# A change to a kernel

A Trainium2 kernel in Tile. Each change is traced through the code before it is run; then its result is given, and at the end why.

## The inputs

From the reference program:

~~~python
D_MODEL = 2048
BATCH = 1
SEQ = 256
DEPTH = 1
CTX_LEN = 256
GRID_W = 64
Q_BLOCK = 128
ROPE_THETA = 10000.0
EPS = 1e-6
ADA_CHUNKS = 6
A_HEADS = 16
A_KV_HEADS = 4
A_HEAD_DIM = 128
B_HEADS = 8
B_HEAD_DIM = 64
B_V_DIM = 2 * B_HEAD_DIM
A_Q = A_HEADS * A_HEAD_DIM
A_KV = A_KV_HEADS * A_HEAD_DIM
B_QK = B_HEADS * 2 * B_HEAD_DIM
B_V = B_HEADS * B_V_DIM
KV_WIDTH = 2 * A_KV + B_QK + B_V
IN_WIDTH = KV_WIDTH + A_Q + B_QK + 2 * D_MODEL
D_FF = -(-8 * D_MODEL // (3 * 256)) * 256
kernel_name = "hybrid_gqa_diffattn_prefix_dit_block"
_drawn_inputs = setup_inputs
def setup_inputs(seed: int = 0) -> dict:
    key = jax.random.key(seed)
    ks = jax.random.split(key, 24)
    f32 = jnp.float32
    L = DEPTH
    def w(k, shape, fan_in, s=1.0):
        return jax.random.normal(k, shape, f32) * (s * fan_in ** -0.5)
    def gain(k, shape):
        return 1.0 + 0.05 * jax.random.normal(k, shape, f32)
    return {
        'x': jax.random.normal(ks[0], (BATCH, SEQ, D_MODEL), f32),
        'c': jax.random.normal(ks[1], (BATCH, D_MODEL), f32),
        'ctx': jax.random.normal(ks[2], (BATCH, CTX_LEN, D_MODEL), f32),
        'c_ctx': jax.random.normal(ks[3], (D_MODEL,), f32),
        'w_ada': w(ks[4], (L, D_MODEL, ADA_CHUNKS * D_MODEL), D_MODEL, 0.5),
        'b_ada': 0.02 * jax.random.normal(ks[5], (L, ADA_CHUNKS * D_MODEL), f32),
        'norm1_g': gain(ks[6], (L, D_MODEL)),
        'w_in': w(ks[7], (L, D_MODEL, IN_WIDTH), D_MODEL),
        'q_norm_a': gain(ks[8], (L, A_HEAD_DIM)),
        'k_norm_a': gain(ks[9], (L, A_HEAD_DIM)),
        'q_norm_b': gain(ks[10], (L, B_HEAD_DIM)),
        'k_norm_b': gain(ks[11], (L, B_HEAD_DIM)),
        'lam_q1': 0.1 * jax.random.normal(ks[12], (L, B_HEAD_DIM), f32),
        'lam_k1': 0.1 * jax.random.normal(ks[13], (L, B_HEAD_DIM), f32),
        'lam_q2': 0.1 * jax.random.normal(ks[14], (L, B_HEAD_DIM), f32),
        'lam_k2': 0.1 * jax.random.normal(ks[15], (L, B_HEAD_DIM), f32),
        'subln_g': gain(ks[16], (L, B_V_DIM)),
        'w_br_a': w(ks[17], (L, A_Q, D_MODEL), A_Q),
        'w_br_b': w(ks[18], (L, B_V, D_MODEL), B_V),
        'w_out': w(ks[19], (L, D_MODEL, D_MODEL), D_MODEL),
        'norm2_g': gain(ks[20], (L, D_MODEL)),
        'w_ff_gate': w(ks[21], (L, D_MODEL, D_FF), D_MODEL),
        'w_ff_up': w(ks[22], (L, D_MODEL, D_FF), D_MODEL),
        'w_ff_down': w(ks[23], (L, D_FF, D_MODEL), D_FF),
    }
def setup_inputs(seed=0):
    import zlib
    import numpy as np
    out = dict(_drawn_inputs(seed))
    spreads = {}
    factors = {'norm1_g': 8.0,
     'q_norm_a': 8.0,
     'k_norm_a': 8.0,
     'q_norm_b': 8.0,
     'k_norm_b': 8.0,
     'lam_q1': 8.0,
     'lam_k1': 4.166,
     'lam_q2': 64.0,
     'lam_k2': 8.0,
     'subln_g': 7.505,
     'norm2_g': 3.681}
    for name, (base, spread) in spreads.items():
        noise = np.random.default_rng([zlib.crc32(name.encode()), seed]).standard_normal(out[name].shape)
        drawn = base * np.exp(spread * noise) if base else spread * noise
        out[name] = __import__('jax').numpy.asarray(drawn.astype(out[name].dtype))
    for name, factor in factors.items():
        out[name] = (out[name] * factor).astype(out[name].dtype)
    return out
~~~

## The kernel

This version passes the check below. Parts that the changes do not touch are left out, as marked.

~~~python
import math
from contextlib import ExitStack
import numpy as np
import concourse.bass as bass
import concourse.tile as tile
from concourse import mybir
from concourse._compat import with_exitstack
from concourse.masks import make_identity
F32 = mybir.dt.float32
F32R = mybir.dt.float32r
AF = mybir.ActivationFunctionType
ALU = mybir.AluOpType
AX = mybir.AxisListType
P = 128
D = 2048
NKT = D // P
SEQ = 256
CTX = 256
GRID_W = 64
ROPE_THETA = 10000.0
EPS = 1e-6
AH, AKV, AD = 16, 4, 128
BH, BD, BV = 8, 64, 128
KVW = 3072
QA0 = KVW
QB0 = KVW + 2048
GA0 = KVW + 3072
GB0 = GA0 + 2048
DFF = 5632
LAM_INIT = 0.8 - 0.6 * math.exp(-0.3 * 0)
CG = 512
WK = 2
WRAW = 8
BIG = 15
WHI = 3
WLO = 3
TURN = 3
BK = 1000
ROWS = 3
@with_exitstack
def hybrid_block(ctx: ExitStack, tc: tile.TileContext, t: dict, out: bass.AP):
    nc = tc.nc
    big = ctx.enter_context(tc.tile_pool(name="big", bufs=BIG))
    wp = ctx.enter_context(tc.tile_pool(name="wp", bufs=3))
    tab = ctx.enter_context(tc.tile_pool(name="tab", bufs=1))
    scr = ctx.enter_context(tc.tile_pool(name="scr", bufs=2))
    sm = ctx.enter_context(tc.tile_pool(name="sm", bufs=4))
    dram = ctx.enter_context(tc.tile_pool(name="dram", bufs=1, space=bass.MemoryType.DRAM))
    psum = ctx.enter_context(tc.tile_pool(name="psum", bufs=2, space=bass.MemoryType.PSUM))
    def big_tile(name, dt=F32):
        return big.tile([P, 2048], dt, tag="big", name=name)
    def mm_ps(name="mm"):
        return psum.tile([P, CG], F32, tag="mm", bufs=4, name=name)
    def tp_ps(name="tp"):
        return psum.tile([P, CG], F32, tag="tp", bufs=2, name=name)
    def s_ps(name="s"):
        return psum.tile([P, CG], F32, tag="s", bufs=2, name=name)
    def scratch(name, n=CG, dt=F32, tag="scr", bufs=3):
        return scr.tile([P, n], dt, tag=tag, bufs=bufs, name=name)
    def small(name, n):
        return sm.tile([P, n], F32, tag=f"sm{n}", name=name)
    ident = tab.tile([P, P], F32, name="ident")
    make_identity(nc, ident)
    neghalf = tab.tile([P, 8], F32, name="neghalf")
    nc.gpsimd.memset(neghalf, -0.5)
    ones = tab.tile([P, 32], F32, name="ones")
    nc.gpsimd.memset(ones, 1.0)
    cst = scratch("cst", CG, tag="sq", bufs=2).rearrange("p (k m) -> p k m", m=32)
    nc.gpsimd.memset(cst, 0.0)
    cin = scratch("cin", P)
    nc.sync.dma_start(out=cin[0:16, :], in_=t["c"].rearrange("b (k p) -> (b k) p", p=P))
    nc.sync.dma_start(out=cin[16:32, :], in_=t["c_ctx"].rearrange("(k p) -> k p", p=P))
    tok_in = [big_tile(f"tok{q}").rearrange("p (i c) -> p i c", i=4) for q in range(4)]
    def load_tokens(src, i0):
        for q in range(4):
            nc.sync.dma_start(out=tok_in[q][:, i0:i0 + 2, :],
                              in_=src[0, :, q * CG:(q + 1) * CG].rearrange("(i p) c -> p i c", p=P))
    load_tokens(t["x"], 2)
    vec = scratch("vec", P)[0:64, :]
    nc.sync.dma_start(out=vec[0:32, :], in_=t["b_ada"][:, 0:2 * D].rearrange("l (k p) -> (l k) p", p=P))
    nc.sync.dma_start(out=vec[32:48, :], in_=t["norm1_g"].rearrange("l (k p) -> (l k) p", p=P))
    nc.sync.dma_start(out=vec[48:64, :], in_=t["norm2_g"].rearrange("l (k p) -> (l k) p", p=P))
# ... lines 83 to 90 left out
    sc = tab.tile([P, 2, NKT], F32, name="sc")
# ... lines 92 to 95 left out
    vt = tab.tile([P, 64], F32, name="vt")
    nc.vector.tensor_copy(out=vt, in_=vps[:, 0:64])
    bada = vt[:, 0:32]
    g1 = vt[:, 32:48]
    g2 = vt[:, 48:64]
    last_pow = []
    def rstd_of(ss, n, dim, name):
        r = small(name, n)
        nc.vector.tensor_scalar(out=r, in0=ss, scalar1=1.0 / dim, scalar2=EPS, op0=ALU.mult, op1=ALU.add)
        last_pow.append(nc.gpsimd.tensor_tensor(out=r, in0=r, in1=neghalf[:, 0:n], op=ALU.pow))
        return r
# ... lines 107 to 122 left out
    def small_loads():
        def to_all(dst, nm):
            nc.gpsimd.dma_start(out=dst, in_=t[nm].partition_broadcast(P).rearrange("p l d -> p (l d)"))
        lamv = scratch("lamv", 4 * BD, tag="p", bufs=4).rearrange("p (i c) -> p i c", i=4)
        for i, nm in enumerate(("lam_q1", "lam_q2", "lam_k1", "lam_k2")):
            to_all(lamv[:, i, :], nm)
        gsub = tab.tile([P, BV], F32, name="gsub")
        to_all(gsub, "subln_g")
        gains, cosin = {}, {}
        for br, hd, tag in (("a", AD, "sq"), ("b", BD, "nr")):
            cosin[br] = scratch("cs", 2 * hd, tag="p", bufs=4).rearrange("p (i w c) -> p i w c", i=2, w=2)
            nc.gpsimd.dma_start(out=cosin[br], in_=t[f"rope_{br}"].rearrange("(i p) w c -> p i w c", p=P))
            gains["k" + br] = tab.tile([P, hd], F32, name=f"g_k{br}") if br == "a" else scratch("gk", hd, tag="on", bufs=1)
# ... lines 136 to 140 left out
    neglam = tab.tile([P, 1], F32, name="neglam")
    def tables():
        for br, hd in (("a", AD), ("b", BD)):
            half = hd // 2
            for qk in ("q", "k"):
                g, tb = gains[qk + br], tab.tile([P, 2, 2, hd], F32, name=f"rp_{qk}{br}")
                for i in range(2):
                    for w in range(2):
                        for h in range(2):
                            nc.gpsimd.tensor_tensor(out=tb[:, i, w, h * half:(h + 1) * half], in0=cosin[br][:, i, w, :],
                                                    in1=g[:, h * half:(h + 1) * half], op=ALU.mult)
                rope[qk + br] = tb
        nc.vector.tensor_scalar(out=gsub, in0=gsub, scalar1=1.0 - LAM_INIT, scalar2=None, op0=ALU.mult)
        nc.vector.tensor_tensor(out=lamv[:, 0:2, :], in0=lamv[:, 0:2, :], in1=lamv[:, 2:4, :], op=ALU.mult)
        lam = small("lam", 2)
        nc.vector.tensor_reduce(out=lam, in_=lamv[:, 0:2, :], axis=AX.X, op=ALU.add)
        nc.scalar.activation(out=lam, in_=lam, func=AF.Exp)
        nc.vector.tensor_tensor(out=neglam, in0=lam[:, 1:2], in1=lam[:, 0:1], op=ALU.subtract)
        nc.vector.tensor_scalar(out=neglam, in0=neglam, scalar1=-LAM_INIT, scalar2=None, op0=ALU.add)
    def load_w(src, r0, c0, nk=WK):
        raw = wp.tile([P, WK, CG], F32, tag="wraw", bufs=WRAW, name="wraw")
        nc.sync.dma_start(out=raw[:, 0:nk], in_=src[r0:r0 + nk * P, c0:c0 + CG].rearrange("(k p) c -> p k c", p=P))
        hi = wp.tile([P, WK, CG], F32R, tag="whi", bufs=WHI, name="whi")
        lo = wp.tile([P, WK, CG], F32R, tag="wlo", bufs=WLO, name="wlo")
        nc.scalar.copy(out=hi[:, 0:nk], in_=raw[:, 0:nk])
        nc.vector.tensor_tensor(out=lo[:, 0:nk], in0=raw[:, 0:nk], in1=hi[:, 0:nk].bitcast(F32), op=ALU.subtract)
        return hi, lo
    def mm3(ps, ah, al, wh, wl, first, last):
        nc.tensor.matmul(ps, lhsT=ah, rhs=wh, start=first, stop=False)
        nc.tensor.matmul(ps, lhsT=ah, rhs=wl, start=False, stop=False)
        nc.tensor.matmul(ps, lhsT=al, rhs=wh, start=False, stop=last)
    def split(hi, lo, src):
        nc.scalar.copy(out=hi, in_=src)
        nc.vector.tensor_tensor(out=lo, in0=src, in1=hi.bitcast(F32), op=ALU.subtract)
    class Parts:
        def __init__(self, name, nkt):
            self.name, self.nkt, self.tiles = name, nkt, {}
        def tile4(self, g):
            if g not in self.tiles:
                self.tiles[g] = big_tile(f"{self.name}{g}", F32R).rearrange("p (h k c) -> p h k c", h=2, c=SEQ)
            return self.tiles[g]
        def at(self, kt, c0=0, n=SEQ):
            v = self.tile4(kt // 4)
            return v[:, 0, kt % 4, c0:c0 + n], v[:, 1, kt % 4, c0:c0 + n]
        def four(self, g, c0=0, n=SEQ):
            v = self.tile4(g)
            return v[:, 0, :, c0:c0 + n], v[:, 1, :, c0:c0 + n]
    w_in = t["w_in"][0]
    w_ada = t["w_ada"][0]
    xT = Parts("xT", NKT)
    acc = {}
    for nm, n in (("ka", 1), ("va", 1), ("kb", 2), ("vb", 2)):
        acc[nm] = [big_tile(f"{nm}{i}") for i in range(n)]
    kv_of = [("ka", 0), ("va", 0), ("kb", 0), ("kb", 1), ("vb", 0), ("vb", 1)]
    def ada_cond(k0, nk):
        ncol = nk * P
        kk = 2 * CG // ncol
        mod = []
        for part in range(2):
            aps = s_ps("ada")
            for q in range(0, NKT, kk):
                wt = wp.tile([P, 2 * CG], F32, tag="wraw", bufs=WRAW, name="wada").rearrange("p (k c) -> p k c", c=ncol)
                nc.sync.dma_start(
                    out=wt, in_=w_ada[q * P:(q + kk) * P, part * D + k0 * P: part * D + k0 * P + ncol].rearrange("(k p) c -> p k c", p=P))
                for j in range(kk):
                    g = (q + j) % 4
                    nc.tensor.matmul(aps[32 * g:32 * g + 32, 0:ncol], lhsT=cst[:, q + j, :], rhs=wt[:, j, :],
                                     start=(q + j < 4), stop=(q + j >= NKT - 4))
                if q + kk == NKT:
                    asb = scratch("asb")
                    nc.scalar.copy(out=asb[:, 0:ncol], in_=aps[:, 0:ncol])
                    atp = tp_ps("atp")
                    for j in range(nk):
                        nc.tensor.transpose(out=atp[:, j * P:(j + 1) * P], in_=asb[:, j * P:(j + 1) * P], identity=ident)
                    m = small(f"mod{part}", 8)
                    mv = m[:, 0:2 * nk].rearrange("p (j w) -> p j w", w=2)
                    nc.vector.tensor_reduce(
                        out=mv, in_=atp[:, 0:ncol].rearrange("p (j g m) -> p j m g", g=4, m=32)[:, :, 0:2, :],
                        axis=AX.X, op=ALU.add)
                    nc.vector.tensor_tensor(out=mv, in0=mv,
                                            in1=bada[:, part * NKT + k0: part * NKT + k0 + nk].unsqueeze(2).to_broadcast([P, nk, 2]), op=ALU.add)
                    mod.append(mv)
                yield None
        shift, scale = mod
        nc.vector.scalar_tensor_tensor(out=scale, in0=scale, scalar=1.0,
                                       in1=g1[:, k0:k0 + nk].unsqueeze(2).to_broadcast([P, nk, 2]), op0=ALU.add, op1=ALU.mult)
        cond_of[k0] = (shift, scale)
    def ada_cond_by_rows(k0, nk):
        ncol = nk * P
        kk = CG // ncol
        both = big_tile("asum")
        sums = [both[:, w * 1024:w * 1024 + 2 * ncol] for w in range(2)]
        for q in range(0, NKT, kk):
            wt = wp.tile([P, 2 * CG], F32, tag="wraw", bufs=WRAW, name="wada").rearrange("p (k c) -> p k c", k=kk)
            for j in range(kk):
                nc.sync.dma_start(out=wt[:, j].rearrange("p (a d) -> p a d", a=2),
                                  in_=w_ada[(q + j) * P:(q + j + 1) * P, :].rearrange("p (a d) -> p a d", d=D)[:, 0:2, k0 * P:k0 * P + ncol])
            for j in range(kk):
                kt = q + j
                w, f0, f1 = wt[:, j], sc[:, 0, kt:kt + 1], sc[:, 1, kt:kt + 1]
                if kt == 0:
                    nc.vector.tensor_scalar(out=sums[0], in0=w, scalar1=f0, scalar2=None, op0=ALU.mult)
                    nc.scalar.mul(out=sums[1], in_=w, mul=f1)
                else:
                    nc.vector.scalar_tensor_tensor(out=sums[0], in0=w, scalar=f0, in1=sums[0], op0=ALU.mult, op1=ALU.add)
                    nc.scalar.mul(out=w, in_=w, mul=f1)
                    nc.gpsimd.tensor_tensor(out=sums[1], in0=w, in1=sums[1], op=ALU.add)
            yield None
        aps = s_ps("ada")
        for part in range(2):
            for w in range(2):
                g = 2 * part + w
                nc.tensor.matmul(aps[32 * g:32 * g + 32, 0:ncol], lhsT=ones, rhs=sums[w][:, part * ncol:(part + 1) * ncol], start=True, stop=True)
        asb = scratch("asb")
        nc.scalar.copy(out=asb[:, 0:ncol], in_=aps[:, 0:ncol])
        yield None
        atp = tp_ps("atp")
        for j in range(nk):
            nc.tensor.transpose(out=atp[:, j * P:(j + 1) * P], in_=asb[:, j * P:(j + 1) * P], identity=ident)
        mod = []
        for part in range(2):
            mv = small(f"mod{part}", 8)[:, 0:2 * nk].rearrange("p (j w) -> p j w", w=2)
            nc.vector.tensor_tensor(
                out=mv, in0=atp[:, 0:ncol].rearrange("p (j g m) -> p j g m", g=4, m=32)[:, :, 2 * part:2 * part + 2, 0],
                in1=bada[:, part * NKT + k0: part * NKT + k0 + nk].unsqueeze(2).to_broadcast([P, nk, 2]), op=ALU.add)
            mod.append(mv)
        shift, scale = mod
        nc.vector.scalar_tensor_tensor(out=scale, in0=scale, scalar=1.0,
                                       in1=g1[:, k0:k0 + nk].unsqueeze(2).to_broadcast([P, nk, 2]), op0=ALU.add, op1=ALU.mult)
        cond_of[k0] = (shift, scale)
        yield None
    cond_of = {}
    cT_of = {}
    def modulated(k0, nk):
        shift, scale = cond_of[k0]
        cT = big_tile("cT", F32R).rearrange("p (h k c) -> p h k c", h=2, c=CTX)
        cT_of[k0] = cT
        for w in range(2):
            for j in range(0, nk, 2):
                tp = tp_ps("xtp")
                hx = scratch("hx")
                m = min(2, nk - j)
                for jj in range(m):
                    kt = k0 + j + jj
                    for i in range(2):
                        c0 = (2 * jj + i) * P
                        nc.tensor.transpose(out=tp[:, c0:c0 + P], identity=ident,
                                            in_=tok_in[kt // 4][:, i + 2 - 2 * w, (kt % 4) * P:(kt % 4 + 1) * P])
                    sl = slice(jj * SEQ, (jj + 1) * SEQ)
                    s_c, b_c = scale[:, j + jj, w:w + 1], shift[:, j + jj, w:w + 1]
                    if jj == 0:
                        nc.vector.tensor_scalar(out=hx[:, sl], in0=tp[:, sl], scalar1=s_c, scalar2=b_c, op0=ALU.mult, op1=ALU.add)
                    else:
                        nc.scalar.activation(out=hx[:, sl], in_=tp[:, sl], func=AF.Identity, scale=s_c, bias=b_c)
                kt = k0 + j
                v, k = (xT.tile4(kt // 4), kt % 4) if w == 0 else (cT, j)
                split(v[:, 0, k:k + m, :], v[:, 1, k:k + m, :], hx[:, 0:m * SEQ].rearrange("p (k c) -> p k c", k=m))
                yield None
    banks = [0]
    def kv_group(si, k0, nk, cg, ws=()):
        nm, idx = kv_of[cg]
        cT = cT_of[k0]
        toks = (2, 3, 0, 1)
        ps = {}
        for tok in toks:
            banks[0] += 1
            ps[tok] = s_ps("mm_s") if banks[0] % BK == 0 else mm_ps()
        order = [(j, tok) for j in range(nk) for tok in toks]
        if ws:
            order.sort(key=lambda e: e[1] < 2)
        wt = {i: w for i, w in enumerate(ws)}
        for n, (j, tok) in enumerate(order):
            if j // WK not in wt:
                wt[j // WK] = load_w(w_in, (k0 + j) * P, cg * CG, min(WK, nk))
            wh, wl = wt[j // WK]
            if tok >= 2:
                ah, al = xT.at(k0 + j, (tok - 2) * P, P)
            else:
                ah, al = cT[:, 0, j, tok * P:(tok + 1) * P], cT[:, 1, j, tok * P:(tok + 1) * P]
            mm3(ps[tok], ah, al, wh[:, j % WK], wl[:, j % WK], j == 0, j == nk - 1)
            if (n + 1) % (2 * nk if ws else 8) == 0 and n + 1 < len(order):
                yield None
        for tok in toks:
            dst = acc[nm][idx][:, tok * CG:(tok + 1) * CG]
            if si == 0:
                nc.scalar.copy(out=dst, in_=ps[tok])
            else:
                nc.vector.tensor_tensor(out=dst, in0=ps[tok], in1=dst, op=ALU.add)
        yield None
    def ada_sum(chunk):
        a = big_tile(f"ada{chunk}")
        nc.gpsimd.memset(a, 0.0)
        nc.gpsimd.dma_start(out=a[0:1, :], in_=t["b_ada"][:, chunk * D:(chunk + 1) * D])
        return a
    def ada_pieces(a, chunk):
        for kt, hf in [(kt, hf) for kt in range(NKT) for hf in range(2)]:
            wt = wp.tile([P, 1024], F32, tag="wraw", bufs=WRAW, name="wada2")
            nc.sync.dma_start(out=wt, in_=w_ada[kt * P:(kt + 1) * P, chunk * D + hf * 1024: chunk * D + (hf + 1) * 1024])
            nc.vector.scalar_tensor_tensor(out=a[:, hf * 1024:(hf + 1) * 1024], in0=wt, scalar=sc[:, 0, kt:kt + 1],
                                           in1=a[:, hf * 1024:(hf + 1) * 1024], op0=ALU.mult, op1=ALU.add)
            yield None
    def ada_gather(a):
        ps = s_ps("adac")
        for g in range(4):
            nc.tensor.matmul(ps[32 * g:32 * g + 32, :], lhsT=ones, rhs=a[:, g * CG:(g + 1) * CG], start=True, stop=True)
        sb = scratch("adac_sb")
        nc.scalar.copy(out=sb, in_=ps)
        return sb
    row_d = dram.tile([2, 4, CG], F32, name="row_d")
    def ada_row(a, i):
        sb = ada_gather(a)
        nc.gpsimd.dma_start(out=row_d[i], in_=sb.rearrange("(g m) c -> g m c", m=32)[:, 0, :])
    def ada_everywhere(name, i):
        a = big_tile(name)
        nc.gpsimd.dma_start(out=a, in_=row_d[i].rearrange("(l g) c -> l (g c)", l=1).partition_broadcast(P).rearrange("p l d -> p (l d)"))
        return a
    def ada_cols(a, dst):
        sb = ada_gather(a)
        tp = tp_ps("adac_tp")
        for j in range(4):
            nc.tensor.transpose(out=tp[:, j * P:(j + 1) * P], in_=sb[:, j * P:(j + 1) * P], identity=ident)
        nc.vector.tensor_copy(out=dst.rearrange("p (g j) -> p j g", g=4),
                              in_=tp.rearrange("p (j g m) -> p j g m", j=4, g=4)[:, :, :, 0])
    def norm_rope(src, br, qk, tok, with_rstd):
        hd = AD if br == "a" else BD
        nh = CG // hd
        half = hd // 2
        sq = scratch("sq", tag="sq", bufs=2)
        nc.scalar.activation(out=sq, in_=src, func=AF.Square)
        ss = small("ss", nh)
        nc.vector.tensor_reduce(out=ss, in_=sq.rearrange("p (h d) -> p h d", d=hd), axis=AX.X, op=ALU.add)
        r = rstd_of(ss, nh, hd, "rstd")
        s3 = src.rearrange("p (h d) -> p h d", d=hd)
        o = scratch("nr", tag="nr", bufs=2)
        o3 = o.rearrange("p (h d) -> p h d", d=hd)
        if tok is None:
            nc.vector.tensor_tensor(out=o3, in0=s3, in1=gains["k" + br].unsqueeze(1).to_broadcast([P, nh, hd]), op=ALU.mult)
        else:
            tb = rope[qk + br]
            nc.vector.tensor_tensor(out=o3, in0=s3, in1=tb[:, tok, 0, :].unsqueeze(1).to_broadcast([P, nh, hd]), op=ALU.mult)
            b3 = sq.rearrange("p (h d) -> p h d", d=hd)
            nc.vector.tensor_tensor(out=b3, in0=s3, in1=tb[:, tok, 1, :].unsqueeze(1).to_broadcast([P, nh, hd]), op=ALU.mult)
            nc.gpsimd.tensor_tensor(out=o3[:, :, 0:half], in0=o3[:, :, 0:half], in1=b3[:, :, half:hd], op=ALU.subtract)
            nc.gpsimd.tensor_tensor(out=o3[:, :, half:hd], in0=o3[:, :, half:hd], in1=b3[:, :, 0:half], op=ALU.add)
        if with_rstd:
            nc.vector.tensor_tensor(out=o3, in0=o3, in1=r.unsqueeze(2).to_broadcast([P, nh, hd]), op=ALU.mult)
        return o, r
    kT = {}
    def keys(br, idx):
        kT[br, idx] = [big_tile(f"k{br}T{idx}", F32 if br == "b" else F32R).rearrange("p (h k) -> p h k", h=4) for _ in range(1 if br == "b" else 2)]
        held = None
        for tok in (0, 1, 2, 3, None):
            if tok is not None:
                o, _ = norm_rope(acc["k" + br][idx][:, tok * CG:(tok + 1) * CG], br, "k", None if tok < 2 else tok - 2, True)
            if held:
                h_o, h_tok = held
                tp = tp_ps("ktp")
                for h in range(4):
                    nc.tensor.transpose(out=tp[:, h * P:(h + 1) * P], in_=h_o[:, h * P:(h + 1) * P], identity=ident)
                dst = [k[:, :, h_tok * P:(h_tok + 1) * P] for k in kT[br, idx]]
                src = tp.rearrange("p (h q) -> p h q", h=4)
                if br == "a":
                    split(*dst, src)
                else:
                    nc.scalar.copy(out=dst[0], in_=src)
            held = None if tok is None else (o, tok)
            yield None
    v_a = []
    def values_a():
        va = acc["va"][0]
        hi, lo = big_tile("vah", F32R), big_tile("val", F32R)
        v_a.extend(v.rearrange("p (t c) -> p t c", c=CG) for v in (hi, lo))
        for tok in range(4):
            sl = slice(tok * CG, (tok + 1) * CG)
            split(hi[:, sl], lo[:, sl], va[:, sl])
            yield None
    def keys_b():
        yield from keys("b", 0)
        yield from keys("b", 1)
    def keys_a():
        yield from keys("a", 0)
        yield from values_a()
    def take(gen, n):
        for _ in range(n):
            if next(gen, gen) is gen:
                return
    def drain(gen):
        for _ in gen:
            pass
    s2 = tab.tile([P, NKT], F32, name="s2")
    b2 = tab.tile([P, NKT], F32, name="b2")
    def ada_later():
        for chunk in (3, 4, 2):
            a = ada_sum(chunk)
            yield from ada_pieces(a, chunk)
            if chunk == 2:
                ada_row(a, 0)
            elif chunk == 3:
                ada_cols(a, b2)
            elif chunk == 4:
                ada_cols(a, s2)
                nc.vector.scalar_tensor_tensor(out=s2, in0=s2, scalar=1.0, in1=g2, op0=ALU.add, op1=ALU.mult)
    late = []
    def after(n, fn):
        late.append([n, fn])
    def tick():
        for e in list(late):
            e[0] -= 1
            if e[0] <= 0:
                late.remove(e)
                e[1]()
    def flush():
        while late:
            late.pop(0)[1]()
    PER = (2, 3, 4, 2, 2, 0)
    steps = [(0, 1), (1, 1), (2, 2), (4, 4), (8, 4), (12, 4)]
    for i in (2, 3):
        row_norm(i, True)
    drain(ada_cond(*steps[0]))
    ws0 = [load_w(w_in, 0, 2 * CG, steps[0][1])]
    load_tokens(t["ctx"], 0)
    mod = modulated(*steps[0])
    next(mod)
    group0 = kv_group(0, *steps[0], 2, ws0)
    next(group0)
    for i in (0, 1):
        row_norm(i, i == 0)
    drain(mod)
    later = ada_later()
    later_keys = iter(())
    for si, (k0, nk) in enumerate(steps):
        last = si == len(steps) - 1
        nxt = iter(()) if last else (ada_cond_by_rows if si >= ROWS else ada_cond)(*steps[si + 1])
        mod = iter(()) if last else modulated(*steps[si + 1])
        if si == 2:
            with tc.issue_after(last_pow[3].ins):
                lamv, gsub, gains, cosin = small_loads()
        if si == 4:
            tables()
        if last:
            later_keys = keys_b()
        for n, cg in enumerate((2, 3, 0, 4, 5, 1)):
            for _ in group0 if si == n == 0 else kv_group(si, k0, nk, cg):
                take(nxt, PER[si])
                if si in (3, 4) and n >= 4:
                    take(later, 2)
                if last and n > 0:
                    take(later_keys, 1)
            if n >= 4:
                drain(nxt)
                take(mod, 2)
        drain(mod)
    def project(src, hl, nkt, c0, evac, kt0=0, side=None, head=1, tail=1):
        ps = [mm_ps() for _ in range(2)]
        nt = nkt // WK
        order = [(i, tk) for i in range(nt) for tk in range(2)]
        order[:2 * head] = [(i, tk) for tk in range(2) for i in range(head)]
        order[-2 * tail:] = [(i, tk) for tk in range(2) for i in range(nt - tail, nt)]
        wt = {}
        for n, (i, tk) in enumerate(order):
            if i not in wt:
                wt[i] = load_w(src, i * WK * P, c0)
            wh, wl = wt[i]
            for j in range(WK):
                k = i * WK + j
                ah, al = hl.at(kt0 + k, tk * P, P)
                mm3(ps[tk], ah, al, wh[:, j], wl[:, j], k == 0, k == nkt - 1)
            if i == nt - 1 and (tail > 1 or tk == 1):
                for x in ([tk] if tail > 1 else range(2)):
                    evac(x, ps[x])
            if n % 2:
                tick()
                if side:
                    side()
                yield None
    oT = Parts("oT", AH + BH)
    o_tiles = {}
    def o_raw(h, n=1):
        if h // 8 not in o_tiles:
            o_tiles[h // 8] = big_tile(f"o{h // 8}")
        return o_tiles[h // 8][:, h % 8 * SEQ:(h % 8 + n) * SEQ]
    def o_parts(g):
        hi, lo = oT.four(g)
        split(hi, lo, o_raw(g * 4, 4).rearrange("p (k c) -> p k c", k=4))
    def softmax(sp, scl):
        mx = small("mx", 1)
        nc.vector.reduce_max(out=mx, in_=sp, axis=AX.X)
        nc.vector.tensor_scalar(out=mx, in0=mx, scalar1=scl, scalar2=-1.0, op0=ALU.mult, op1=ALU.mult)
        p = scratch("p", tag="p", bufs=4)
        rs = small("rs", 1)
        nc.scalar.activation(out=p, in_=sp, func=AF.Exp, scale=scl, bias=mx, accum_out=rs)
        nc.vector.reciprocal(out=rs, in_=rs)
        return p, rs
    def q_evac(qT, rq, br):
        def f(tk, ps):
            o, r = norm_rope(ps, br, "q", tk, False)
            hd = AD if br == "a" else BD
            nc.vector.tensor_scalar(out=rq[tk], in0=r, scalar1=hd ** -0.5, scalar2=None, op0=ALU.mult)
            def turn():
                tp = tp_ps("qtp")
                for h in range(4):
                    nc.tensor.transpose(out=tp[:, h * P:(h + 1) * P], in_=o[:, h * P:(h + 1) * P], identity=ident)
                src = tp.rearrange("p (h q) -> p h q", h=4)
                if br == "a":
                    split(qT[:, 0, :, tk * P:(tk + 1) * P], qT[:, 1, :, tk * P:(tk + 1) * P], src)
                else:
                    nc.vector.tensor_copy(out=qT[:, 0, :, tk * P:(tk + 1) * P], in_=src)
            after(4 + tk, turn)
        return f
    q_of = {}
    def q_group(br, grp):
        qT = big_tile("qT", F32R if br == "a" else F32).rearrange("p (h k c) -> p h k c", h=2, c=SEQ)
        rq = [sm.tile([P, 8], F32, tag="rq", bufs=4, name="rq") for _ in range(2)]
        if br == "a":
            rq = [r[:, 0:4] for r in rq]
        q_of[br, grp] = (qT, rq)
        return project(w_in, xT, NKT, (QA0 if br == "a" else QB0) + grp * CG, q_evac(qT, rq, br), side=side_work)
    def front(br, u):
        grp, hh = unit(br, u)
        qT, rq = q_of[br, grp]
        pr = []
        for i in range(2):
            sp = s_ps()
            if br == "a":
                kh, kl = [k[:, grp, :] for k in kT["a", 0]]
                qh, ql = [qT[:, x, hh, i * P:(i + 1) * P] for x in range(2)]
                mm3(sp, qh, ql, kh, kl, True, True)
                p, rs = softmax(sp, rq[i][:, hh:hh + 1])
                nc.scalar.mul(out=p, in_=p, mul=rs)
                pr.append(p)
            else:
                tk, rows = u % 2, slice(i * BD, (i + 1) * BD)
                nc.tensor.matmul(sp, lhsT=qT[rows, 0, hh, tk * P:(tk + 1) * P], rhs=kT["b", grp][0][rows, hh, :], start=True, stop=True)
                pr.append(softmax(sp, rq[tk][:, 2 * hh + i:2 * hh + i + 1]))
        if br == "a":
            return pr
        (p0, r0), (p1, r1) = pr
        nc.vector.tensor_tensor(out=r1, in0=r1, in1=neglam, op=ALU.mult)
        nc.scalar.mul(out=p1, in_=p1, mul=r1)
        nc.vector.scalar_tensor_tensor(out=p0, in0=p0, scalar=r0, in1=p1, op0=ALU.mult, op1=ALU.add)
        return [p0]
    on_of = {}
    def back(br, u, pr):
        grp, hh = unit(br, u)
        if br == "a":
            pT = big_tile("pT", F32R).rearrange("p (h k c) -> p h k c", h=2, c=SEQ)
        else:
            pT = big_tile("pT")[:, 0:CG].rearrange("p (k c) -> p k c", k=4)
        for i, p in enumerate(pr):
            tp = tp_ps("ptp")
            for kt in range(4):
                nc.tensor.transpose(out=tp[:, kt * P:(kt + 1) * P], in_=p[:, kt * P:(kt + 1) * P], identity=ident)
            src = tp.rearrange("p (k q) -> p k q", k=4)
            if br == "a":
                split(pT[:, 0, :, i * P:(i + 1) * P], pT[:, 1, :, i * P:(i + 1) * P], src)
            else:
                nc.scalar.copy(out=pT, in_=src)
        yield None
        op = s_ps("o")
        if br == "a":
            for kt in range(4):
                vh, vl = [v[:, kt, grp * AD:(grp + 1) * AD] for v in v_a]
                mm3(op[:, 0:SEQ], vh, vl, pT[:, 0, kt, :], pT[:, 1, kt, :], kt == 0, kt == 3)
            nc.scalar.copy(out=o_raw(grp * 4 + hh), in_=op[:, 0:SEQ])
            return
        vb = acc["vb"][grp].rearrange("p (t c) -> p t c", c=CG)
        tk = u % 2
        if tk == 0:
            on_of[grp, hh] = scr.tile([P, 2, BV], F32, tag="on", bufs=1, name="on")
        on = on_of[grp, hh]
        for kt in range(4):
            nc.tensor.matmul(op[:, 0:BV], lhsT=pT[:, kt, :], rhs=vb[:, kt, hh * BV:(hh + 1) * BV], start=(kt == 0), stop=(kt == 3))
        junk = scratch("junk_o", tag="sq", bufs=2)
        ss = small("sso", 1)
        nc.scalar.activation(out=junk[:, 0:BV], in_=op[:, 0:BV], func=AF.Square, accum_out=ss)
        r = rstd_of(ss, 1, BV, "rstdo")
        nc.vector.scalar_tensor_tensor(out=on[:, tk, :], in0=op[:, 0:BV], scalar=r, in1=gsub, op0=ALU.mult, op1=ALU.mult)
        if tk == 1:
            yield None
            tp = tp_ps("otp")
            for i in range(2):
                nc.tensor.transpose(out=tp[:, i * P:(i + 1) * P], in_=on[:, i, :], identity=ident)
            nc.scalar.copy(out=o_raw(AH + grp * 4 + hh), in_=tp[:, 0:SEQ])
    def unit(br, u):
        return (u // 4, u % 4) if br == "a" else (u // 8, u // 2 % 4)
    gate_d = dram.tile([2, 2, P, D], F32, name="gate_d")
    def gate_evac(w, cg):
        def f(tk, ps):
            g = scratch("gate")
            nc.scalar.copy(out=g, in_=ps)
            nc.gpsimd.dma_start(out=gate_d[w, tk, :, cg * CG:(cg + 1) * CG], in_=g)
        return f
    turns = [0]
    chores = [later_keys]
    def side_work():
        turns[0] += 1
        if turns[0] % 2:
            take(later, 1)
        take(chores[-1], 1)
    q_order = [("b", g) for g in range(2)] + [("a", g) for g in range(4)]
    gates = [(w, cg) for w in range(2) for cg in range(4)]
    units = [("b", u) for u in range(16)] + [("a", u) for u in range(16)]
    done, ready, started = set(), set(), []
    def filler():
        while len(started) < len(q_order) or gates:
            if len(started) < len(q_order) and len(started) - len(done) < 2:
                q = q_order[len(started)]
                started.append(q)
                for _ in q_group(*q):
                    pieces[0] += 1
                    yield None
                after(6, lambda q=q: ready.add(q))
            else:
                w, cg = gates.pop(0)
                for _ in project(w_in, xT, NKT, (GA0, GB0)[w] + cg * CG, gate_evac(w, cg), side=side_work):
                    pieces[0] += 1
                    yield None
    pieces = [0]
    all_pieces = (len(q_order) + len(gates)) * (NKT // WK)
    fill = filler()
    work = []
    for n, (br, u) in enumerate(units):
        q = (br, unit(br, u)[0])
        if n == 8:
            chores.append(keys_a())
        if n == 16:
            drain(chores[-1])
        while q not in ready:
            take(fill, 1)
        share = (all_pieces - pieces[0]) / (len(units) - n)
        goal = pieces[0] + share
        pr = front(br, u)
        if n + 1 == len(units) or (units[n + 1][0], unit(*units[n + 1])[0]) != q:
            done.add(q)
        def on():
            for w in list(work):
                if next(w, w) is w:
                    work.remove(w)
        on()
        take(fill, 2)
        on()
        while pieces[0] + 0.5 < goal and next(fill, fill) is not fill:
            pass
        work.append(back(br, u, pr))
    drain(fill)
    w_bra, w_brb, w_out = t["w_br_a"][0], t["w_br_b"][0], t["w_out"][0]
    mT = Parts("mT", NKT)
    for cg in range(4):
        m = [scratch(f"m{tk}") for tk in range(2)]
        gs = {}
        def load_gates(w):
            for tk in range(2):
                g = scratch("gin", tag="p", bufs=4)
                nc.gpsimd.dma_start(out=g, in_=gate_d[w, tk, :, cg * CG:(cg + 1) * CG])
                nc.scalar.activation(out=g, in_=g, func=AF.Sigmoid)
                gs[w, tk] = g
        def gated(w):
            def f(tk, ps):
                g = gs[w, tk]
                if w == 1:
                    nc.vector.tensor_tensor(out=m[tk], in0=ps, in1=g, op=ALU.mult)
                else:
                    nc.vector.tensor_tensor(out=g, in0=ps, in1=g, op=ALU.mult)
                    nc.vector.tensor_tensor(out=m[tk], in0=m[tk], in1=g, op=ALU.add)
                    after(2 + tk, turn(tk))
            return f
        def turn(tk, cg=cg, m=m):
            def f():
                tp = tp_ps("mtp")
                for j in range(4):
                    nc.tensor.transpose(out=tp[:, j * P:(j + 1) * P], in_=m[tk][:, j * P:(j + 1) * P], identity=ident)
                hi, lo = mT.four(cg, tk * P, P)
                split(hi, lo, tp.rearrange("p (h q) -> p h q", h=4))
            return f
        if cg == 0:
# ... lines 716 to 718 left out
        for k, _ in enumerate(project(w_brb, oT, BH, cg * CG, gated(1), kt0=AH)):
# ... lines 720 to 730 left out
        for k, _ in enumerate(project(w_bra, oT, AH, cg * CG, gated(0))):
# ... lines 732 to 735 left out
    ssx_all = tab.tile([P, 8], F32, name="ssx")
    ssx = [ssx_all[:, 0:4], ssx_all[:, 4:8]]
    x2_d = dram.tile([2, P, D], F32, name="x2_d")
    def out_evac(cg):
        def f(tk, ps):
            xr = scratch("xr", tag="p", bufs=4)
            nc.gpsimd.dma_start(out=xr, in_=t["x"][0, tk * P:(tk + 1) * P, cg * CG:(cg + 1) * CG])
            y = xn[tk][:, cg * CG:(cg + 1) * CG]
            nc.vector.tensor_tensor(out=y, in0=ps, in1=a2[:, cg * CG:(cg + 1) * CG], op=ALU.mult)
            nc.vector.tensor_tensor(out=y, in0=y, in1=xr, op=ALU.add)
            junk = scratch("junk_x")
            nc.scalar.activation(out=junk, in_=y, func=AF.Square, accum_out=ssx[tk][:, cg:cg + 1])
            nc.gpsimd.dma_start(out=x2_d[tk, :, cg * CG:(cg + 1) * CG], in_=y)
        return f
# ... lines 750 to 773 left out
    NFT = DFF // P
# ... lines 775 to 779 left out
        def g_evac(tk, ps):
            nc.scalar.activation(out=act[tk], in_=ps, func=AF.Silu)
        def u_evac(tk, ps):
            nc.vector.tensor_tensor(out=act[tk], in0=ps, in1=act[tk], op=ALU.mult)
            after(2 + tk, turn(tk))
        def turn(tk, cg=cg, act=act):
            def f():
                tp = tp_ps("ftp")
                for j in range(4):
                    nc.tensor.transpose(out=tp[:, j * P:(j + 1) * P], in_=act[tk][:, j * P:(j + 1) * P], identity=ident)
                hi, lo = fT.four(cg, tk * P, P)
                split(hi, lo, tp.rearrange("p (h q) -> p h q", h=4))
            return f
# ... lines 793 to 799 left out
        for _ in project(w_u, hT, NKT, cg * CG, u_evac):
# ... lines 801 to 806 left out
        def d_evac(tk, ps):
            xr = scratch("xr2", tag="p", bufs=4)
            nc.gpsimd.dma_start(out=xr, in_=x2_d[tk, :, cg * CG:(cg + 1) * CG])
            y = scratch("y")
            nc.vector.tensor_tensor(out=y, in0=ps, in1=a5[:, cg * CG:(cg + 1) * CG], op=ALU.mult)
            nc.vector.tensor_tensor(out=y, in0=y, in1=xr, op=ALU.add)
            (nc.sync if cg == 3 else nc.gpsimd).dma_start(out=out[0, tk * P:(tk + 1) * P, cg * CG:(cg + 1) * CG], in_=y)
        drain(project(w_d, fT, NFT, cg * CG, d_evac, tail=TURN if cg == 3 else 1))
_INS = ["x", "c", "ctx", "c_ctx", "w_ada", "b_ada", "norm1_g", "w_in", "q_norm_a", "k_norm_a", "q_norm_b", "k_norm_b",
        "lam_q1", "lam_k1", "lam_q2", "lam_k2", "subln_g", "w_br_a", "w_br_b", "w_out", "norm2_g",
        "w_ff_gate", "w_ff_up", "w_ff_down"]
def _rope_table(head_dim):
    n = head_dim // 4
    f = (np.float32(ROPE_THETA) ** (-np.arange(n, dtype=np.float32) / np.float32(n))).astype(np.float32)
    rows = SEQ // GRID_W
    row = np.repeat(np.arange(rows, dtype=np.float32), GRID_W)
    col = np.tile(np.arange(GRID_W, dtype=np.float32), rows)
    ang = np.concatenate([row[:, None] * f, col[:, None] * f], axis=-1).astype(np.float32)
    return np.stack([np.cos(ang), np.sin(ang)], axis=1).astype(np.float32)
def kernel(**inputs):
# ... lines 827 to 833 left out
    for name, a in given.items():
        arrays[f"in_{name}_dram"] = a
        t[name] = nc.dram_tensor(f"in_{name}_dram", a.shape, mybir.dt.from_np(a.dtype), kind="ExternalInput").ap()
    out = nc.dram_tensor("out_0_dram", (1, SEQ, D), F32, kind="ExternalOutput").ap()
# ... lines 838 to 842 left out
~~~

## The check

Each version is built for the chip and then run in the instruction-level simulator with its race detector on. The run must end, and the outputs must be finite and agree with the reference within bounds. A version can fail by a data race, a semaphore race, a deadlock, NaN or inf, wrong values, a read of memory that it has not written, or a refusal by the build. The simulator fills memory that was never written with NaN and refuses most reads of bytes that still belong to an earlier tile. Tile gives a tile its slot at its first write; tiles of one tag take their slots in the order in which the code first writes them, while other ready work may be reordered; a deadlock over slots is found when the kernel is built.

## Change 1, to the kernel above

~~~diff
--- before.py
+++ after.py
@@ -387,7 +387,7 @@
         return o, r
     kT = {}
     def keys(br, idx):
-        kT[br, idx] = [big_tile(f"k{br}T{idx}", F32 if br == "b" else F32R).rearrange("p (h k) -> p h k", h=4) for _ in range(1 if br == "b" else 2)]
+        kT[br, idx] = [big_tile(f"k{br}T{idx}", F32R).rearrange("p (h k) -> p h k", h=4) for _ in range(2)]
         held = None
         for tok in (0, 1, 2, 3, None):
             if tok is not None:
@@ -399,10 +399,7 @@
                     nc.tensor.transpose(out=tp[:, h * P:(h + 1) * P], in_=h_o[:, h * P:(h + 1) * P], identity=ident)
                 dst = [k[:, :, h_tok * P:(h_tok + 1) * P] for k in kT[br, idx]]
                 src = tp.rearrange("p (h q) -> p h q", h=4)
-                if br == "a":
-                    split(*dst, src)
-                else:
-                    nc.scalar.copy(out=dst[0], in_=src)
+                split(*dst, src)
             held = None if tok is None else (o, tok)
             yield None
     v_a = []
@@ -414,10 +411,10 @@
             sl = slice(tok * CG, (tok + 1) * CG)
             split(hi[:, sl], lo[:, sl], va[:, sl])
             yield None
-    def keys_b():
-        yield from keys("b", 0)
+    kb1_done = []
+    def keys_next():
         yield from keys("b", 1)
-    def keys_a():
+        kb1_done.append(True)
         yield from keys("a", 0)
         yield from values_a()
     def take(gen, n):
@@ -478,7 +475,7 @@
         if si == 4:
             tables()
         if last:
-            later_keys = keys_b()
+            later_keys = keys("b", 0)
         for n, cg in enumerate((2, 3, 0, 4, 5, 1)):
             for _ in group0 if si == n == 0 else kv_group(si, k0, nk, cg):
                 take(nxt, PER[si])
@@ -541,15 +538,12 @@
                 for h in range(4):
                     nc.tensor.transpose(out=tp[:, h * P:(h + 1) * P], in_=o[:, h * P:(h + 1) * P], identity=ident)
                 src = tp.rearrange("p (h q) -> p h q", h=4)
-                if br == "a":
-                    split(qT[:, 0, :, tk * P:(tk + 1) * P], qT[:, 1, :, tk * P:(tk + 1) * P], src)
-                else:
-                    nc.vector.tensor_copy(out=qT[:, 0, :, tk * P:(tk + 1) * P], in_=src)
+                split(qT[:, 0, :, tk * P:(tk + 1) * P], qT[:, 1, :, tk * P:(tk + 1) * P], src)
             after(4 + tk, turn)
         return f
     q_of = {}
     def q_group(br, grp):
-        qT = big_tile("qT", F32R if br == "a" else F32).rearrange("p (h k c) -> p h k c", h=2, c=SEQ)
+        qT = big_tile("qT", F32R).rearrange("p (h k c) -> p h k c", h=2, c=SEQ)
         rq = [sm.tile([P, 8], F32, tag="rq", bufs=4, name="rq") for _ in range(2)]
         if br == "a":
             rq = [r[:, 0:4] for r in rq]
@@ -559,33 +553,40 @@
         grp, hh = unit(br, u)
         qT, rq = q_of[br, grp]
         pr = []
-        for i in range(2):
-            sp = s_ps()
-            if br == "a":
+        if br == "a":
+            for i in range(2):
+                sp = s_ps()
                 kh, kl = [k[:, grp, :] for k in kT["a", 0]]
                 qh, ql = [qT[:, x, hh, i * P:(i + 1) * P] for x in range(2)]
                 mm3(sp, qh, ql, kh, kl, True, True)
                 p, rs = softmax(sp, rq[i][:, hh:hh + 1])
                 nc.scalar.mul(out=p, in_=p, mul=rs)
                 pr.append(p)
-            else:
-                tk, rows = u % 2, slice(i * BD, (i + 1) * BD)
-                nc.tensor.matmul(sp, lhsT=qT[rows, 0, hh, tk * P:(tk + 1) * P], rhs=kT["b", grp][0][rows, hh, :], start=True, stop=True)
-                pr.append(softmax(sp, rq[tk][:, 2 * hh + i:2 * hh + i + 1]))
-        if br == "a":
             return pr
+        tk = u % 2
+        sps = [s_ps() for _ in range(2)]
+        for n, (x, y) in enumerate(((0, 0), (0, 1), (1, 0))):
+            for i in range(2):
+                rows = slice(i * BD, (i + 1) * BD)
+                nc.tensor.matmul(sps[i], lhsT=qT[rows, x, hh, tk * P:(tk + 1) * P], rhs=kT["b", grp][y][rows, hh, :],
+                                 start=(n == 0), stop=(n == 2))
+        for i in range(2):
+            pr.append(softmax(sps[i], rq[tk][:, 2 * hh + i:2 * hh + i + 1]))
         (p0, r0), (p1, r1) = pr
         nc.vector.tensor_tensor(out=r1, in0=r1, in1=neglam, op=ALU.mult)
         nc.scalar.mul(out=p1, in_=p1, mul=r1)
         nc.vector.scalar_tensor_tensor(out=p0, in0=p0, scalar=r0, in1=p1, op0=ALU.mult, op1=ALU.add)
         return [p0]
     on_of = {}
+    pT_b = []
     def back(br, u, pr):
         grp, hh = unit(br, u)
         if br == "a":
             pT = big_tile("pT", F32R).rearrange("p (h k c) -> p h k c", h=2, c=SEQ)
         else:
-            pT = big_tile("pT")[:, 0:CG].rearrange("p (k c) -> p k c", k=4)
+            if u == 0:
+                pT_b.append(big_tile("pTb"))
+            pT = pT_b[0][:, u % 4 * CG:(u % 4 + 1) * CG].rearrange("p (k c) -> p k c", k=4)
         for i, p in enumerate(pr):
             tp = tp_ps("ptp")
             for kt in range(4):
@@ -661,8 +662,11 @@
     work = []
     for n, (br, u) in enumerate(units):
         q = (br, unit(br, u)[0])
+        if n == 2:
+            chores.append(keys_next())
         if n == 8:
-            chores.append(keys_a())
+            while ("b", 1) not in kT or not kb1_done:
+                take(chores[-1], 1)
         if n == 16:
             drain(chores[-1])
         while q not in ready:
~~~

### Trace

1. Hunks in order.
- `keys`: every `kT` becomes two F32R "big" tiles, so each b key set grows from one slot to two.
- `keys` store: `split` replaces the plain copy.
- `keys_b`/`keys_a` become `keys_next`, with flag `kb1_done`.
- Last projection step: only `keys("b", 0)` runs.
- `q_evac`/`q_group`: b queries become F32R hi/lo in the same `qT` slot.
- `front`: b scores use three products into two "s" banks.
- `back`: b `pT` becomes a quarter of one lasting "big" tile `pTb`.
- Unit loop: `keys_next` is appended at n == 2, and n == 8 forces key set 1 to finish.
- `BIG = 15` is not touched.

2. Do the operands of the new score matmuls fit? `rows` is 0:64 or 64:128 on both operands, both F32R. `kT[...][y][rows, hh, :]` is 512 columns, one bank. `split` writes `qT[:, 0]` and `qT[:, 1]`, so both x values have data. `sps[0]` and `sps[1]` are different tiles, hence different banks, so interleaving start/stop groups cannot clear each other's bits: the Trainium skill's PSUM page limits the `first_mm` clear to the bank holding the output. The two row tiles write different banks. This closes.

3. Is key set 0 complete before unit 0? In the last step, takes happen for n > 0. Each nk = 4 group has 16 entries and yields at 8 and at the end, so 5 groups give 10 takes. `keys("b", 0)` needs 5. `acc["kb"][0]` is finished after n = 0. This closes.

4. Does `pTb` lose data? Unit 0 writes quarter 0, unit 4 rewrites it. The dependency tracking orders that write after unit 0's matmuls. Closes; but the tile now holds its slot from unit 0's back through unit 15's back.

5. How many "big" slots are held after the last step? `acc`: ka, va, kb1, vb0, vb1 = 5 (kb0 has been read out). xT: 4, total 9. The `later` generator was taken 8 times in si 3 and 8 in si 4, so chunk 3 stands at 16 of 32 pieces and `ada3` is live: 10. kb0T hi and lo: 12. `cT`, `asum` and `tok_in` have had their last reads.

6. Timeline of the unit loop, in pieces. Group (b,0) takes pieces 1 to 8; `after(4 + tk, turn)` is registered before tick 8, so the turns run at ticks 11 and 12 and write `qT(b0)`: 13. `after(6, ...)` makes it ready at 14. Unit 0: share (112-14)/32 = 3.06, ending at piece 17. (b,1)'s evacuation falls at tick 16, its turns at 19 and 20. Unit 1: `on()` runs back 0 at piece 17, writing `pTb`: 14. Tick 19 writes `qT(b1)`: 15. The unit ends at piece 20. All 15 slots are held.

7. Unit 2: `chores.append(keys_next())`. `on()` runs back 1's first stage. Tick 21 normalizes token block 0 of kb1. Tick 22 normalizes block 1 and transposes block 0 into a "tp" bank, then `split` must first-write kb1T hi and lo. These are tiles 16 and 17. In tag order they precede `o2`, which back 1 first writes at unit 3.

8. Does the old order confirm the count? Before: ka, va, vb0, vb1, xT 4, ada, kb0T, kb1T, qT 2, pT, o2 = 15, exactly `BIG`. The change adds two lo tiles and keeps kb1 alive at the time of the first write, so the margin is gone.

9. Can a slot be released by later ready work? Take kb1 first. Its last readers are the `norm_rope` calls for blocks 2 and 3. The transposes of blocks 0 and 1 fill the two "tp" banks and free both "nr" buffers, so blocks 2 and 3 can be normalized ahead of the splits. The claim in step 7 that two slots are missing at once needs this correction: kb1 may be freed, and hi then gets its slot. Lo still needs one more.

10. Candidates for lo. Both `ktp` tiles need their lo `split` before "tp" is released, so with `tp` at `bufs=2` no later transpose can start.
- kb0T and qT(b0) are read by unit 7's `front`. Unit 2's back is stuck at its `ptp`, so its p0 stays. "p" has `bufs=4`: units 2, 3 and 4 hold p0, unit 5 needs two more and has one. Unit 7 is not reached.
- vb0 and `pTb` need the backs, which need "tp".
- ka needs later norms, but "nr" holds blocks 2 and 3, waiting for "tp".
- xT has readers in q groups and gates to the end of filling.
- qT(b1) is read by units 8 to 15.
- va is read by `values_a`, after `keys("a", 0)`.
- `ada3`: its last reader is the gather, on take 17 of the remaining run, at turn 33. It uses an "s" tile, which in tag order follows the fronts of units 5 and later; those stall on "p". Not released.
No holder can finish without lo.

11. Could a different allocation order help? `o2` comes after lo in write order, and it is one more lasting tile, making 17 wanted even with kb1 gone. The extra buffers are not spare anywhere in the "big" pool.

12. Remaining places. At n == 8, `while ("b", 1) not in kT or not kb1_done` would pull `keys_next` until the append if it had not come yet, and the flag is set on the resume after the fifth yield; the host loop ends. The chore at n == 16 is the same generator, drained. `neglam` and `gsub` use is unchanged. The pool size is unchanged since `BIG` is, so space does not grow. The left-out lines (kernel, norm2, row_norm, small_loads) do not enter the count above.

13. Weighing: numerics and banks look sound. The "big" slots demand 17 at the first split of key set 1, 16 after the best reordering, against 15, with every holder waiting behind the same split through "tp", "p" and "nr". This cycle is found while building, before any value is computed. The forecast is a deadlock over slots.

Verdict before the run: it deadlocks (chance of passing: 6 in 100).

### Result

The version deadlocked.

~~~text
DeadlockException: Deadlock detected!
Tile otp_3524 (needed by I-3525, InstMatmult from kernel.py::623) is waiting for a slot of tag 'tp' of pool 'psum' (bufs=2); all of that tag's slots are held by ktp_3439, ktp_3492.
Tile kbT1_3400 (needed by I-3445, InstTensorTensor from kernel.py::174) is waiting for a slot of tag 'big' of pool 'big' (bufs=15); all of that tag's slots are held by ada3_1525, ka0_116, kbT0_2412, kbT0_2413, kbT1_3399, pTb_3256, qT_2795, qT_2982, va0_117, vb0_120, vb1_121, xT0_234, xT1_1051, xT2_1583, xT3_2197.
Tile nr_3649 (needed by I-3650, InstTensorTensor from kernel.py::377) is waiting for a slot of tag 'nr' (without tag= or offset=, a tile's tag is its name) of pool 'scr' (bufs=2); all of that tag's slots are held by nr_3486, nr_3566.
Tile wraw_4523 (needed by I-4524, InstDMACopy from kernel.py::162) is waiting for a slot of tag 'wraw' (without tag= or offset=, a tile's tag is its name) of pool 'wp' (bufs=8); all of that tag's slots are held by wada2_4003, wada2_4058, wada2_4132, wada2_4215, wada2_4277, wada2_4351, wada2_4434, wada2_4485.
If the tiles on a line above must be live at the same time, raise bufs= for their tag or give some of them another tag.
  line 842, in kernel: with tile.TileContext(nc) as tc:
~~~

## Trying a fix

Steps 7, 9 and 10 found this: `kbT1_3400`, the low tile at line 174, lacks a sixteenth `big` slot while `ktp_3439` and `ktp_3492` hold `tp`. The repair must start key set 1 after set 0's last use and keep `pTb` out of `big`.

~~~diff
--- before.py
+++ after.py
@@ -579,5 +579,4 @@
         return [p0]
     on_of = {}
-    pT_b = []
     def back(br, u, pr):
         grp, hh = unit(br, u)
@@ -585,7 +584,5 @@
             pT = big_tile("pT", F32R).rearrange("p (h k c) -> p h k c", h=2, c=SEQ)
         else:
-            if u == 0:
-                pT_b.append(big_tile("pTb"))
-            pT = pT_b[0][:, u % 4 * CG:(u % 4 + 1) * CG].rearrange("p (k c) -> p k c", k=4)
+            pT = scratch("pTb").rearrange("p (k c) -> p k c", k=4)
         for i, p in enumerate(pr):
             tp = tp_ps("ptp")
@@ -608,5 +605,5 @@
         tk = u % 2
         if tk == 0:
-            on_of[grp, hh] = scr.tile([P, 2, BV], F32, tag="on", bufs=1, name="on")
+            on_of[grp, hh] = scr.tile([P, 2, BV], F32, tag="scr", bufs=3, name="on")
         on = on_of[grp, hh]
         for kt in range(4):
@@ -663,7 +660,6 @@
     for n, (br, u) in enumerate(units):
         q = (br, unit(br, u)[0])
-        if n == 2:
+        if n == 8:
             chores.append(keys_next())
-        if n == 8:
             while ("b", 1) not in kT or not kb1_done:
                 take(chores[-1], 1)
~~~

In code order `big` peaks at 15: before unit 8, with the first `kaT` write at piece 39, and with `vah` and `val` at 43; `va` frees before `qT` of a0 at 51. `on` moves to `scr`, where `on`, `pTb` and one gate or gather copy fill three. Space does not grow. The exact margins and left-out lines remain risks. Chance of passing: 83 in 100.

The patched version passed the check.

The pass confirms that key set 1 at `n == 8`, `pTb` outside `big` and `on` in `scr` suffice together; it was not run on a chip. The patch cures the fault and keeps three products. It gives up preparing set 1 during units 2 to 7. "Must" in the cause is too strong: enough added `big` slots would also break this cycle, if the memory has room for them, which was not tried. Moving `on` away from `gk` was not tested alone. Left-out lines were not guessed at.

## Why change 1 failed

The rule comes from the check's text: a tile gets its slot at its first write, in code order within a tag, so the oldest waiting tile needs a holder whose remaining readers can still run. Before the change, a b key set was one tile, filled by one `nc.scalar.copy` for each token block, so its transpose bank waited for no second `big` tile, and the 15 slots sufficed.

On a chip. The build stops while the instructions are being ordered, so no program exists and nothing reaches a chip.

The trace in hindsight. The forecast was right. Steps 9 and 10 decided it: hi took the slot that `kb1` released, and lo found none. The holders match steps 5 and 6 once `kb1` is replaced by hi, and the filled "nr" slots bear out step 9.

One detail of step 10 is false: the fronts of units 4 and 5 do not run on until "p" is full. Unit 2's `op = s_ps("o")` is written in the code before unit 4's score tiles of tag "s", and its matmul needs the `pT` behind the blocked `ptp`. So unit 4's `front` already stops there, and only units 2 and 3 hold a p0. The message accordingly lists no wait on "p". The first blocked transpose it names is that of back 1's third stage, which the code writes before unit 2's `ptp`. Step 10's conclusion stands, since unit 7 and the gather are still not reached. The patched version first writes key set 1 after unit 7's `front`, the last reader of set 0.

To carry over. When a change splits tiles of a shared tag into hi and lo pairs or moves where they are made, list that tag's live tiles at the new first write. Then check, for each slot that is missing, whether some holder's remaining readers can run without a slot that the unfinished split keeps, either directly or through tiles of other tags. If none can, the build deadlocks. When a first write moves later, check also which tiles its inputs now keep alive in other tags.
